# A change to a kernel

A Trainium2 kernel in raw Bass. Each change is traced through the code before it is run; then its result is given, and at the end why.

## The inputs

From the reference program:

~~~python
D_MODEL = 1024
BATCH = 1
SEQ = 2048
DEPTH = 1
CONV_WIDTH = D_MODEL // 2
CONV_KERNEL = 31
SSM_WIDTH = D_MODEL // 2
SSM_GROUP = 16
SSM_GROUPS = SSM_WIDTH // SSM_GROUP
SSM_STATE = 64
FFN_HIDDEN = ((8 * D_MODEL + 3 * 256 - 1) // (3 * 256)) * 256
IN_COLS = 2 * CONV_WIDTH + SSM_WIDTH + 2 * D_MODEL
N_MOD = 6
EPS = 1e-6
DT_MIN = 1e-3
DT_MAX = 1e-1
kernel_name = "hybrid_conv_s5_gated_block"
_drawn_inputs = setup_inputs
def setup_inputs(seed: int = 0) -> dict:
    key = jax.random.key(seed)
    ks = jax.random.split(key, 32)
    f32 = jnp.float32
    L, D, G, P, H = DEPTH, D_MODEL, SSM_GROUPS, SSM_STATE, SSM_GROUP
    def nrm(k, shape, fan_in):
        return jax.random.normal(k, shape, f32) * fan_in ** -0.5
    def gain(k, shape):
        return 1.0 + 0.05 * jax.random.normal(k, shape, f32)
    n_idx = jnp.arange(P, dtype=f32)
    a_re = -0.5 + 0.01 * jax.random.normal(ks[8], (L, G, P), f32)
    a_im = math.pi * n_idx[None, None, :] + 0.01 * jax.random.normal(ks[9], (L, G, P), f32)
    log_dt = jax.random.uniform(ks[10], (L, G), f32, math.log(DT_MIN), math.log(DT_MAX))
    return {
        "x": jax.random.normal(ks[0], (BATCH, SEQ, D), f32),
        "c": jax.random.normal(ks[1], (BATCH, D), f32),
        "w_ada": nrm(ks[2], (L, D, N_MOD * D), D) * 0.5,
        "b_ada": 0.02 * jax.random.normal(ks[3], (L, N_MOD * D), f32),
        "norm1_g": gain(ks[4], (L, D)),
        "w_in": nrm(ks[5], (L, D, IN_COLS), D),
        "conv_w": nrm(ks[6], (L, CONV_KERNEL, CONV_WIDTH), CONV_KERNEL),
        "conv_b": 0.02 * jax.random.normal(ks[7], (L, CONV_WIDTH), f32),
        "conv_ln_g": gain(ks[11], (L, CONV_WIDTH)),
        "conv_ln_b": 0.02 * jax.random.normal(ks[12], (L, CONV_WIDTH), f32),
        "conv_proj": nrm(ks[13], (L, CONV_WIDTH, D), CONV_WIDTH),
        "ssm_a_re": a_re,
        "ssm_a_im": a_im,
        "ssm_b_re": nrm(ks[14], (L, G, P, H), 2 * H),
        "ssm_b_im": nrm(ks[15], (L, G, P, H), 2 * H),
        "ssm_c_re": nrm(ks[16], (L, G, H, P), P),
        "ssm_c_im": nrm(ks[17], (L, G, H, P), P),
        "ssm_d": jax.random.normal(ks[18], (L, SSM_WIDTH), f32),
        "ssm_log_dt": log_dt,
        "ssm_glu": nrm(ks[19], (L, SSM_WIDTH, 2 * D), SSM_WIDTH),
        "w_out": nrm(ks[20], (L, D, D), D),
        "norm2_g": gain(ks[21], (L, D)),
        "w_ffn_in": nrm(ks[22], (L, D, 2 * FFN_HIDDEN), D),
        "w_ffn_out": nrm(ks[23], (L, FFN_HIDDEN, D), FFN_HIDDEN),
        "final_g": gain(ks[24], (D,)),
    }
def setup_inputs(seed=0):
    import zlib
    import numpy as np
    out = dict(_drawn_inputs(seed))
    spreads = {}
    factors = {'b_ada': 3.234,
     'norm1_g': 8.0,
     'conv_b': 8.0,
     'conv_ln_g': 8.0,
     'conv_ln_b': 25.82,
     'ssm_a_re': 64.0,
     'ssm_a_im': 64.0,
     'ssm_b_re': 64.0,
     'ssm_b_im': 64.0,
     'ssm_c_re': 64.0,
     'ssm_c_im': 64.0,
     'ssm_log_dt': 64.0,
     'norm2_g': 3.82}
    for name, (base, spread) in spreads.items():
        noise = np.random.default_rng([zlib.crc32(name.encode()), seed]).standard_normal(out[name].shape)
        drawn = base * np.exp(spread * noise) if base else spread * noise
        out[name] = __import__('jax').numpy.asarray(drawn.astype(out[name].dtype))
    for name, factor in factors.items():
        out[name] = (out[name] * factor).astype(out[name].dtype)
    return out
~~~

## The kernel

This version passes the check below. Parts that the changes do not touch are left out, as marked.

~~~python
from contextlib import ExitStack
import numpy as np
import concourse.bass as bass
from concourse import mybir
ALU = mybir.AluOpType
ACT = mybir.ActivationFunctionType
F32 = mybir.dt.float32
F32R = mybir.dt.float32r
BF16 = mybir.dt.bfloat16
I32 = mybir.dt.int32
P = 128
EPS = 1e-6
class Steps:
    def __init__(self, sem, stages):
        self.sem, self.at, self.names, self.next = sem, {}, dict(stages), {}
# ... lines 16 to 32 left out
def build(nc, x, c, w_ada, b_ada, norm1_g, w_in, conv_w, conv_b, conv_ln_g, conv_ln_b, conv_proj,
# ... lines 34 to 37 left out
    G, NST, HG = ssm_b_re.shape[1:]
    FF = w_ffn_out.shape[1]
    SW = G * HG
# ... lines 41 to 50 left out
    NQ = G // GQ
    GT = P // HG
    HALO = TAPS - 1
    CH = 1024
    HALF = D // 2
    ADA = 8
    SLABS = [(k, h, r) for h in range(2) for r in range(2) for k in range(2)]
    RAW, SPL = 3, 2
    SSM = 4
    assert 2 * NST == P and KC == 4 and KS == 4 and KD == 8 and NQ == 4 and x.shape[0] == 1
    assert KF % 2 == 0 and GT == T
    o_ssm, o_gl = 2 * CW, 2 * CW + SW
    conv_chunks = [[("in", m * P), ("in", CW + m * P)] for m in range(KC)]
    ssm_chunks = [("in", o_ssm + m * P) for m in range(KS)]
    FIRST_CHUNKS = [ssm_chunks + sum(conv_chunks, [])]
    FIRST_CHUNKS += [conv_chunks[0] + ssm_chunks[0:2] + conv_chunks[1] + ssm_chunks[2:4] + conv_chunks[2]
                     + conv_chunks[3]] * (NB - 1)
    WEIGHT_CHUNKS = [("in", o_gl + i * P) for i in range(2 * KD)]
    for p in range(KD // 2):
        WEIGHT_CHUNKS += [("glu", 2 * p * P), ("glu", D + 2 * p * P)]
    WEIGHT_CHUNKS += [("proj", 2 * p * P) for p in range(KD // 2)]
    WEIGHT_CHUNKS += [("out", h, j) for h in range(2) for j in range(KD // 2)]
    WEIGHT_CHUNKS = [first + WEIGHT_CHUNKS for first in FIRST_CHUNKS]
    NW = len(WEIGHT_CHUNKS[0])
    NA = KD + 1
    PIECES = [("mul", 0, 0), ("mul", 0, 1)]
    for k in range(1, NA):
        PIECES += [(op, k, half) for op in ("mul", "add") for half in range(2)]
    PIECE_AT = []
    for part in range(NB):
        if part == 0:
            at = [(0, w) for w in (3, 4, 6, 7, 7, 7, 9, 10, 11, 12, 13, 13, 13, 13)]
            at += [(0, w) for w in (20, 20, 20, 20, 22, 22, 22, 22)] + [(0, w) for w in range(24, 36)]
        else:
            at = [(part - 1, w) for w in range(38, NW)]
            at += [(part, w) for w in range(1, 11)] + [(part, w) for w in range(21, 35)]
        assert len(at) == len(PIECES)
        PIECE_AT.append(at)
    assert NW % RAW == 0 and NW % SPL == 0
    R2 = range(2)
    NG = SEQ // (2 * TB)
    NPAIR = KF
    PRODUCTS = ["B11", "T1", "T2", "B21", "T3", "B22", "T4"]
    WEIGHTS = ["A11", "S1", "S2", "A12", "S3", "S4", "A22"]
    N1 = NG * NPAIR
    KH = KD // 2
    ROWS_FROM = 12
    T_FROM = 2
    OUT = ["M1", "M7", "M2", "M6", "M5", "M3", "M4"]
    KH2 = KF // 2
    NP = 7 * NG
    N2 = NP * KH2
    OW, HR = 4, 7
    QUARTER = {"M1": "a", "M7": "c", "M2": "b", "M6": "c", "M5": "a", "M3": "b", "M4": "d"}
    SUMMED = ["M7", "M6", "M5", "M3"]
    TSUMS = ["T1", "T3", "T2", "T4"]
    B_OF = {"M1": (0, 0), "M2": (1, 0), "M3": (1, 1), "M7": "T3", "M6": "T2", "M5": "T1", "M4": "T4"}
    K_PARTS = [(k, min(k + 3, KF // 2)) for k in range(0, KF // 2, 3)]
    OUT_BANKS = [[7, 0, 2, 4], [1, 3, 5, 6]]
    assert NB == 2 * NG and NPAIR % 2 == 0
    x2_d = nc.dram_tensor("x2_scratch", (SEQ, D), F32).ap()
    hid_d = nc.dram_tensor("hid_scratch", (FF, SEQ), F32).ap()
    tsum_d = nc.dram_tensor("tsum_scratch", (KH2 * P, 4, HALF), F32).ap()
    us_d = nc.dram_tensor("us_scratch", (SW, T, NC), F32).ap()
    ys_d = nc.dram_tensor("ys_scratch", (SW, T, NC), F32).ap()
    wt_d = nc.dram_tensor("wt_scratch", (P, G, P), F32).ap()
    vk_d = nc.dram_tensor("vk_scratch", (P, G, 2, P), F32).ap()
    x_d, out_d = x[0], out[0]
    win_d = w_in[0].rearrange("(k p) n -> p k n", p=P)
    proj_d = conv_proj[0].rearrange("(k p) n -> p k n", p=P)
    glu_d = ssm_glu[0].rearrange("(k p) n -> p k n", p=P)
    wout_d = w_out[0].rearrange("(k p) n -> p k n", p=P)
    fin_d = w_ffn_in[0].rearrange("(k p) n -> p k n", p=P)
    fout_d = w_ffn_out[0].rearrange("(k p) n -> p k n", p=P)
    ada_d = w_ada[0].rearrange("(k p) n -> p k n", p=P)
    with ExitStack() as ctx:
        cursor = [(nc.sbuf_base + 63) // 64 * 64]
        def place(name, shape, dtype=F32, at=None):
            size = int(np.prod(shape[1:])) * (2 if dtype == BF16 else 4)
            off = cursor[0] if at is None else at
            t = nc.alloc_sbuf_tensor_at(name, list(shape), dtype, offset=off)
            if at is None:
# ... lines 133 to 143 stand in the diff
        tr_at = cursor[0]
        tr = [place(f"tr{s}", [P, TB]) for s in range(4)]
        dt_at = cursor[0]
        dt_ = [place(f"dt{s}", [P, TB]) for s in range(4)]
        junk = place("junk", [P, D], BF16)
        g2b = place("g2b", [P, D])
        ident = place("ident", [P, P])
        mean_w = place("mean_w", [P, P])
        unit_at = cursor[0]
        cursor[0] += 384
        zero1, eps1, half_pi, sign, nsign = (place(n, [P, 1], at=unit_at + 32 * i) for i, n in enumerate(
            ("zero1", "eps1", "half_pi", "sign", "nsign")))
        part128 = place("part128", [P, 1], at=unit_at + 352)
        ss, sd, rs, ss2, sd2, rs2 = (place(n, [P, TT], at=unit_at + 160 + 32 * i) for i, n in enumerate(
            ("ss", "sd", "rs", "ss2", "sd2", "rs2")))
        mod = place("mod", [P, 4 * KD])
        vt = place("vt", [P, 6 * KD + 3 * KD + 3 * KC])
        bmod, ng = vt[:, 0:6 * KD], vt[:, 7 * KD:9 * KD]
        cvec = vt[:, 9 * KD:].rearrange("p (a k) -> p a k", a=3)
        scale = [place(f"scale{n}", [P, KD]) for n in range(2)]
        align()
        g1b_at = cursor[0]
        g1b = place("g1b", [P, D])
# ... lines 167 to 175 stand in the diff
        sin_t = place("sin_t", [P, NC + 1, G])
        align()
        kept = cursor[0]
        ssm_at = cursor[0]
        ssm_m = [place(f"ssm_m{s}", [P, CH]) for s in range(SSM)]
        xr = [place(f"xr{s}", [P, HALF], at=ssm_at + s * HALF * 4) for s in range(4)]
        yn_at = cursor[0]
        yn_hi = place("yn_hi", [P, KC, TB], F32R)
        ync_at = cursor[0]
        yn_lo = place("yn_lo", [P, KC, TB], F32R)
        ys_hi = place("ys_hi", [P, KS, TB], F32R)
        yz_at = cursor[0]
        ys_lo = place("ys_lo", [P, KS, TB], F32R)
        mc_at = cursor[0]
        m_hi = place("m_hi", [P, KD, TB], F32R)
        ms_at = cursor[0]
        m_lo = place("m_lo", [P, KD, TB], F32R)
        end_kept = cursor[0]
        xs = place("xs", [P, TT, D])
        uz = place("uz", [P, KS, T, NC], at=yn_at)
        sq = place("sq", [P, KC, TB], at=yn_at)
        yc = place("yc", [P, KC, TB], at=ync_at)
        yz = place("yz", [P, KS, T, NC], at=yz_at)
        sg_c = place("sg_c", [P, KD, TB], at=mc_at)
        sg_s = place("sg_s", [P, KD, TB], at=ms_at)
        cursor[0] = end_kept
# ... lines 202 to 207 stand in the diff
                   "T3": end_kept, "B22": mc_at, "T4": ms_at}
        assert uc_at + 32768 <= kept and ssm_at + 24576 == ync_at and ync_at + 16384 == yz_at
        assert spare_at >= end_kept + 16384
        xc_hi = {n: place(f"xc_hi_{n}", [P, KH, TB], F32R, at=a) for n, a in slot_at.items()}
        xc_lo = {n: place(f"xc_lo_{n}", [P, KH, TB], F32R, at=a + 8192) for n, a in slot_at.items()}
# ... lines 213 to 220 stand in the diff
        fsum4 = tr[2]
        assert spare_at + 4096 <= 229376
        fraw = raw + [place("fraw3", [P, CH], at=g1b_at)]
        fsum = [place(f"fsum{n}", [P, KH * P], at=dt_at + n % 2 * 2048) for n in range(4)]
        row_pair = place("row_pair", [P, 2, D], at=ssm_at)
        tw_at = h_at + 24576
        tw = place("tw", [P, 4, HALF], at=tw_at)
        ow_at = [tw_at, tw_at + 4096, ssm_at, ssm_at + 4096]
        ow_hi = [place(f"ow_hi{n}", [P, HALF], F32R, at=a) for n, a in enumerate(ow_at)]
        ow_lo = [place(f"ow_lo{n}", [P, HALF], F32R, at=a + 2048) for n, a in enumerate(ow_at)]
        quarter_at = {"a": h_at, "b": ssm_at + 8192, "c": uc_at, "d": mc_at}
        quarter = {n: place(f"quarter_{n}", [P, KH2, TB], at=a) for n, a in quarter_at.items()}
        rest = KH2 * TB * 4
        assert rest <= 24576 and rest + 8192 <= 32768 and len(fw_at) == HR
        hid_hi = [place(f"hid_hi{n}", [P, TB], F32R, at=a) for n, a in enumerate(fw_at)]
        hid_lo = [place(f"hid_lo{n}", [P, TB], F32R, at=a + 2048) for n, a in enumerate(fw_at)]
        vsum = place("vsum", [P, TT, HALF], at=slot_at["T3"])
        wsum = place("wsum", [P, TT, HALF], at=slot_at["T3"] + 8192)
        x3_at = [a + rest + i * 4096 for a in (uc_at, ssm_at + 8192, mc_at) for i in R2] + [tr_at, tr_at + 4096]
        x3 = [[place(f"x3_{half}{i}", [P, D], at=x3_at[4 * half + i]) for i in range(TT)] for half in R2]
        fgb = place("fgb", [P, D], at=dt_at)
        xg = quarter["a"]
        def early(at, end, *buffers):
            cursor[0] = at
            made = [place(*b) for b in buffers]
            assert cursor[0] <= end, (buffers[0][0], cursor[0], end)
            return made
        nv_rows = 6 * KD + 3 * KD + 3 * KC
        jarg, jtmp, nat_v, nat_a, nat_w, iota_i, iota_f, cx = early(
            ssm_at, yn_at, ("jarg", [P, 2, T + 1, G]), ("jtmp", [P, T + 1, G]), ("nat_v", [nv_rows, P]),
            ("nat_a", [2 * G, P]), ("nat_w", [KC * TAPS, P]), ("iota_i", [P, NC + 1], I32),
            ("iota_f", [P, NC + 1]), ("cx", [P, 2, 4, P]))
        nat_b = early(tr_at, tr_at + 16384, ("nat_b0", [G, 2, NST, HG]), ("nat_b1", [G, 2, NST, HG]))
        vm, = early(ync_at, mc_at, ("vm", [P, G, T + 1, HG]))
        ktmp, = early(wst_at, spare_at, ("ktmp", [P, NC + 1, G]))
        wm, = early(ms_at, end_kept, ("wm", [P, G, T, HG]))
        sv, jexp, jer, jei, b1, ptmp, modrow, zc, dvec, ddiag, zt, one_row, turns = early(
            mc_at, ms_at, ("sv", [P, 12, G]), ("jexp", [P, T + 1, G]), ("jer", [P, T + 1, G]),
            ("jei", [P, T + 1, G]), ("b1", [P, G, HG]), ("ptmp", [P, G, HG]), ("modrow", [4, HALF]),
            ("zc", [P, KD, 7]), ("dvec", [HG, G]), ("ddiag", [HG, G, HG]), ("zt", [P, P]),
            ("one_row", [P, 7]), ("turns", [P, 2]))
        kst, = early(ms_at, end_kept, ("kst", [HG, G, T, HG]))
        ada = [place(f"ada{s}", [P, KD // 2, HALF], at=a) for s, a in enumerate(
            (ync_at, ync_at + 8192, ync_at + 16384, ms_at, ms_at + 8192, turn_at, turn_at + 8192, h_at))]
        acc = place("acc", [P, D], at=spare_at)
        cact = vt[:, 6 * KD:7 * KD]
        ada_part = g2b
        bank = [ctx.enter_context(nc.psum_tensor(f"bank{i}", [P, 512], F32)) for i in range(8)]
        Z, Q = [0, 1, 2, 3], [4, 5, 6, 7]
        def sem(name):
            return ctx.enter_context(nc.semaphore(name))
        R = range
        norm_act = ["ns0", "ns1", "ns2", "ns3", "nsd"]
        norm_dve = ["nms", "nr", "nx0", "nx1", "nx2", "nx3"]
        h_steps = [f"h{k}" for k in R(KD)]
        h_act = [n for k in R(KD) for n in (f"hh{k}", f"h{k}")]
        h_dve = [f"hl{k}" for k in R(KD)]
        GY, GE = [8] * NB, [13] * NB
        pair = lambda p: (2 * p, 2 * p + 1)
        gl = lambda lo, hi: [f"gl{i}" for i in R(lo, hi)]
        TURN = [[0, 1, 2], [3, 4, 5], [6, 7], []]
        MADE = ["g1", "sh2", "sc2", "g2"]
        by_row = lambda b: MADE[b][0] == "g"
        ad = lambda b: ["ad0", "ad1"] if by_row(b) else ["ad0"]
        def pe_steps(b):
            ssm_in_ = lambda *ms: [f"us{m}" for m in ms]
            conv_in = lambda *ms: [f"u{a}{m}" for m in ms for a in "ag"]
            quarters = [f"S{q}" for q in R(NQ)]
            if b == 0:
                names = ssm_in_(*R(KS)) + conv_in(0) + ["ct0", "ct1"] + [f"wt{n}" for n in R(8)] + conv_in(1, 2, 3)
                names += [f"kk{n}" for n in R(8)] + quarters
            else:
                names = conv_in(0) + ssm_in_(0, 1) + conv_in(1) + ssm_in_(2, 3) + conv_in(2) + quarters + conv_in(3)
            names += gl(0, GY[b])
            for q in R(NQ):
                names += [f"Y{q}", f"gl{GY[b] + q}"]
            names += gl(GY[b] + NQ, 2 * KD)
            for p in R(KD // 2):
                ln, zb = [["ln1"], ["ln2"], [], []][p], [f"zb{m}" for m in pair(p)]
                names += [f"za{m}" for m in pair(p)] + (ln + zb if b else zb + ln)
# ... lines 301 to 394 left out
        raw_in = [sem(f"raw_in{s}") for s in R(RAW)]
# ... lines 396 to 410 left out
        wsum_done, whi_done, wlo_done = sem("wsum_done"), sem("whi_done"), sem("wlo_done")
# ... lines 412 to 478 left out
        def _(dve):
# ... lines 480 to 498 left out
            def angles(sines, cosines, tmp, angle, n, name):
                flat = lambda a: a.rearrange("p a b -> p (a b)")
                steps = iota_f[:, 0:n].unsqueeze(2).broadcast_to([P, n, G])
                link(v.tensor_tensor(sines, steps, angle.unsqueeze(1).broadcast_to([P, n, G]), ALU.mult))
# ... lines 503 to 555 left out
            link(v.tensor_copy(sv[:, 0:2, :].rearrange("p a g -> p (a g)"), bank[0][:, 0:2 * G]))
# ... lines 557 to 560 left out
            link(v.tensor_tensor(jexp[:], iota_f[:, 0:T + 1].unsqueeze(2).broadcast_to([P, T + 1, G]),
                                 lg.unsqueeze(1).broadcast_to([P, T + 1, G]), ALU.mult))
# ... lines 563 to 598 left out
            def by_h(a):
                return a.unsqueeze(2).broadcast_to([P, G, HG])
# ... lines 601 to 622 left out
            link(v.tensor_tensor(sin_t[:], iota_f[:].unsqueeze(2).broadcast_to([P, NC + 1, G]),
                                 ph.unsqueeze(1).broadcast_to([P, NC + 1, G]), ALU.mult), "angles")
# ... lines 625 to 638 left out
            def skip_term():
                link(v.tensor_tensor(ddiag[:], ident[0:HG, 0:HG].unsqueeze(1).broadcast_to([HG, G, HG]),
                                     dvec[:].unsqueeze(2).broadcast_to([HG, G, HG]), ALU.mult))
# ... lines 642 to 654 left out
            link(v.tensor_copy(mag_k[:, :, 1:], mag_t[:].unsqueeze(2).broadcast_to([P, G, NC])))
# ... lines 656 to 682 left out
            def mixers(b, last=False):
# ... lines 684 to 718 left out
                v.tensor_copy(wst[:, :, 0], carry[:]).then_inc(*vec.step(b, "in"))
# ... lines 720 to 738 left out
                v.tensor_copy(carry[:], wst[:, :, NC]).then_inc(*vec.step(b, "last"))
# ... lines 740 to 751 left out
                v.tensor_tensor(ctmp[:], ctmp[:], sin_t[:, NC, :], ALU.mult)\
                    .then_inc(*vec.step(b, "dc1"))
                v.tensor_tensor(carry[:], carry[:], cos_t[:, NC, :], ALU.mult).then_inc(*vec.step(b, "dc2"))
                wait_self(b, "dc2")
                v.tensor_tensor(carry[:], carry[:], ctmp[:], ALU.subtract).then_inc(*vec.step(b, "dc3"))
# ... lines 757 to 1057 left out
        def _(act):
# ... lines 1059 to 1092 left out
            for n, src in enumerate((ssm_a_re[0], ssm_a_im[0])):
                for half in R(2):
                    act.dma_start(nat_a[n * G:(n + 1) * G, half * NST:(half + 1) * NST], src).then_inc(poles_in, 16)
# ... lines 1096 to 1110 left out
            s.activation(mag_t[:], sv[:, 4, :], ACT.Exp, scale=float(T)).then_inc(*scal.step("pro", "m8"))
# ... lines 1112 to 1165 left out
            def mixers(b, next_x, row, which, last=False):
# ... lines 1167 to 1235 left out
                exchange(ctmp[:], carry[:], carry_in)
# ... lines 1237 to 1554 left out
        def _(pe):
# ... lines 1556 to 1601 left out
            for n in R(2):
                turned = bank[4 + n][:].rearrange("p (g h) -> p g h", h=HG)
                for h in R(HG):
                    ins = t.transpose(turned[:, :, h], nat_b[n][:, :, :, h].rearrange("g a p -> g (a p)"),
                                      ident[0:G, 0:G])
# ... lines 1607 to 1638 left out
            def mixers(b, last=False):
                chunk = [0]
                def next_chunk():
                    chunk[0] += 1
                    pe.wait_ge(split_done, RAW + b * NW + chunk[0])
                    return (chunk[0] - 1) % SPL
                def layer(name, ws, first_col, width, kt, xh, xl):
                    wait_bank(b, name)
                    hi = w_hi[ws][:].rearrange("p (k n) -> p k n", n=width)
                    lo = w_lo[ws][:].rearrange("p (k n) -> p k n", n=width)
# ... lines 1649 to 1758 left out
                for f in R(2):
                    for j in R(KD // 2):
# ... lines 1761 to 1763 left out
                        for kk in R(2):
                            k = 2 * j + kk
                            for i in R(TT):
# ... lines 1767 to 1771 left out
                                t.matmul(dst, m_hi[:, k, cols], w_hi[slot][:, wcols], start=(k == 0), stop=False)
                                t.matmul(dst, m_lo[:, k, cols], w_hi[slot][:, wcols], start=False, stop=False)
                                ins = t.matmul(dst, m_hi[:, k, cols], w_lo[slot][:, wcols], start=False,
# ... lines 1775 to 1859 left out
        def _(pool):
# ... lines 1861 to 1872 left out
            g.memset(carry[:], 0.0).then_inc(x2_out[3], 1)
# ... lines 1874 to 1903 left out
            for b in R(NB):
                for w in R(NW):
                    pool.wait_ge(raw_in[w % RAW], 16 * (b * (NW // RAW) + w // RAW + 1))
                    if w >= SPL:
                        pool.wait_ge(*chunk_used[b][w - SPL])
                    elif b:
                        pool.wait_ge(*chunk_used[b - 1][NW - SPL + w])
                    src, hi, lo = raw[w % RAW], w_hi[w % SPL], w_lo[w % SPL]
# ... lines 1912 to 1961 left out
        def _(sp):
# ... lines 1963 to 1966 left out
            def load_small():
# ... lines 1968 to 1977 left out
                sp.dma_start(vk_d[:, :, 1, :], zt[:].unsqueeze(1).broadcast_to([P, G, P])).then_inc(zeros_in, 16)
# ... lines 1979 to 1997 left out
            def load(b, n, key):
                dst = raw[n % RAW]
# ... lines 2000 to 2008 left out
                sp.dma_start(d, src).then_inc(raw_in[n % RAW], 16)
# ... lines 2010 to 2041 left out
            def load_pair(q):
                for up in R(2):
# ... lines 2044 to 2046 left out
                    elif r < RAW:
# ... lines 2048 to 2170 left out
~~~

## The check

Each version is built for the chip and then run in the instruction-level simulator with its race detector on. The run must end, and the outputs must be finite and agree with the reference within bounds. A version can fail by a data race, a semaphore race, a deadlock, NaN or inf, wrong values, a read of memory that it has not written, or a refusal by the build. The simulator fills memory that was never written with NaN and refuses most reads of bytes that still belong to an earlier tile. The race detector takes semaphore waits and drains, with what follows from them, as order. Queue order serves between TensorE's matmuls and transposes, except in the row-tile case below; on another engine it does not order a compute instruction's write after an earlier compute instruction's read, whatever the distance. It also counts as data races, when nothing orders them, two engines on one PSUM bank and 32-partition quadrant, reads included; two matmuls from different row tiles of one tiling mode into one bank and quadrant; and two Pool instructions in which different Q7 cores both read or both write the same 16 partitions, the cores being counted from each operand's start partition. A wait on an engine's compute instruction covers its earlier compute instructions. Most reads of SBUF or PSUM bytes last written under another tensor's name are refused, padding included.

## Change 1, to the kernel above

~~~diff
--- before.py
+++ after.py
@@ -133,11 +133,14 @@
                 cursor[0] = (off + size + 63) // 64 * 64
             return t
         def align():
-            cursor[0] += (raw_at - cursor[0]) % 512
+            cursor[0] += (h_at - cursor[0]) % 512
         raw_at = cursor[0]
         raw = [place(f"raw{s}", [P, CH]) for s in range(RAW)]
-        w_hi = [place(f"w_hi{s}", [P, CH], F32R) for s in range(SPL)]
-        w_lo = [place(f"w_lo{s}", [P, CH], F32R) for s in range(SPL)]
+        split_at = cursor[0]
+        w_at = [split_at + 64, split_at + 4096 + 128, split_at + 2 * 4096 + 256, split_at + 3 * 4096 + 320]
+        w_hi = [place(f"w_hi{s}", [P, CH], F32R, at=w_at[s]) for s in range(SPL)]
+        w_lo = [place(f"w_lo{s}", [P, CH], F32R, at=w_at[SPL + s]) for s in range(SPL)]
+        cursor[0] = split_at + 2 * SPL * 4096 + 384
         h_at = cursor[0]
         h_hi = place("h_hi", [P, KD, TB], F32R)
         h_lo = place("h_lo", [P, KD, TB], F32R)
@@ -167,9 +170,6 @@
         uc_at = cursor[0]
         uc = place("uc", [P, KC, HALO + TB])
         cwt = place("cwt", [P, KC, TAPS])
-        carry = place("carry", [P, G])
-        ctmp = place("ctmp", [P, G])
-        mag_t = place("mag_t", [P, G])
         mag_k = place("mag_k", [P, G, NC + 1])
         turn_at = cursor[0]
         cos_t = place("cos_t", [P, NC + 1, G])
@@ -202,6 +202,9 @@
         u8 = place("u8", [P, G, NC])
         wst_at = cursor[0]
         wst = place("wst", [P, G, NC + 1])
+        carry = place("carry", [P, G])
+        ctmp = place("ctmp", [P, G])
+        mag_t = place("mag_t", [P, G])
         align()
         spare_at = cursor[0]
         slot_at = {"B11": uc_at, "T1": uc_at + 16384, "T2": ssm_at + 8192, "B21": ssm_at + 24576,
@@ -213,8 +216,7 @@
         xs2 = place("xs2", [P, TT, D], at=slot_at["T1"])
         stage = [[place(f"stage{kh}{c}", [P, KH, TB], at=h_at + (2 * kh + c) * 8192) for c in R2]
                  for kh in R2]
-        fw_at = [spare_at, yz_at, yz_at + 4096, raw_at + RAW * 4096, raw_at + RAW * 4096 + 8192,
-                 raw_at + RAW * 4096 + 4096, raw_at + RAW * 4096 + 12288]
+        fw_at = [spare_at, yz_at, yz_at + 4096, w_at[0], w_at[2], w_at[1], w_at[3]]
         fw_hi = [place(f"fw_hi{i}", [P, KH * P], F32R, at=a) for i, a in enumerate(fw_at)]
         fw_lo = [place(f"fw_lo{i}", [P, KH * P], F32R, at=a + 2048) for i, a in enumerate(fw_at)]
         fcopy, fsum2 = (place(n, [P, TB], at=dt_at + (2 + i) * 2048) for i, n in enumerate(("fcopy", "fsum2")))
~~~

### Trace

1. Hunks in order. (a) `align()` takes its residue from `h_at`. `w_hi`/`w_lo` get explicit offsets `w_at`, 64 to 320 bytes of skew, and the cursor is set to `split_at + 2 * SPL * 4096 + 384`. (b) `carry`, `ctmp`, `mag_t` leave the area after `cwt`. (c) They are placed after `wst`, before `align()` and `spare_at`. (d) The last four entries of `fw_at` become `w_at[0], w_at[2], w_at[1], w_at[3]`. No instruction, semaphore or bank changes.

2. Do the four split buffers overlap? CH = 1024, so each takes 4096 bytes. From `split_at`: w_hi0 64..4160, w_hi1 4224..8320, w_lo0 8448..12544, w_lo1 12608..16704. The new cursor is 16384+384 = 16768, so `h_at` starts past all of them. raw2 ends at `split_at`. The indices `w_at[s]` and `w_at[SPL + s]` are 0,1 and 2,3. Disjoint, and all at multiples of 64, which suits 4-byte elements.

3. Do `fw_hi`/`fw_lo` still lie over the same buffers as before? The old offsets from raw_at+RAW*4096 were 0, 8192, 4096, 12288, being w_hi0, w_lo0, w_hi1, w_lo1. The new list has that order. Each holds 2048+2048 bytes (KH*P = 512 fp32), exactly the 4096 of one split buffer; `hid_hi`/`hid_lo` have the same size. The pairing of old owner and new owner is kept, so a wait written for w_hi0's last reader still covers fw 3.

4. Is `h_at` known when `align` runs? `align()` is a closure, and the printed calls, before `g1b_at`, before `kept` and before `spare_at`, come after `h_at = cursor[0]`. Formerly h_at − raw_at was 28672 = 56*512, so both residues were equal; now it is 29056, and the residue follows `h_at`. Distances from `h_at` up to `g1b_at` and `uc_at` therefore stay as they were.

5. The `uc_at` area, with TB = 512, T = 8, NC = 64, G = 32. uc is 4*542*4 = 8672, rounded to 8704; cwt 496, rounded to 512; so `mag_k` starts at 9216 (was 9600). It takes 8320: `turn_at` 17536 (was 17920), sin_t 25856, end 34176. Aligned, `kept` = uc_at+34304 (was 34816). The assert `uc_at + 32768 <= kept` holds.

6. Do the overlays there meet a new tensor because of the 384-byte slide? B11 lo 8192..16384 still covers the uc tail, cwt and mag_k. T1's first slice 16384..18432 covers mag_k and cos_t in both versions; its low part's first slice 24576..26624 covers cos_t and sin_t in both. xs2's 4096-byte rows meet the same pairs. quarter c ends at 22528, and x3 22528..26624 meets cos_t and sin_t as before. ada5 and ada6 go by `turn_at` and end at 33920, below kept. No pair is new.

7. The new home: u8 is 8192 bytes, wst 8320, so `carry` sits at end_kept+16512, ctmp at 16640, mag_t at 16768, end 16896 = 33*512. `align()` adds nothing. Previously 16512 was rounded to 16896, so these bytes were padding and `spare_at` keeps its distance from end_kept.

8. Who else writes 16512..16896? `xs` is 16384 long from end_kept; T3 hi/lo, and vsum with wsum, end at 16384. `ktmp` from `wst_at` is 8320 and ends exactly at carry. `kst` and `wm` stop by end_kept. `acc` and fw 0 start at `spare_at`. Nothing printed reaches the three tensors.

9. Lifetimes: `g.memset(carry[:], 0.0)` writes carry before `wst[:, :, 0]` is copied from it; `v.tensor_copy(carry[:], wst[:, :, NC])` touches disjoint bytes. `mag_t` is written by the Exp and read by the mag_k copy. The prologue's ktmp in wst cannot clobber them. All accesses go by name, so their waits are as before, and the former overlap with B11 is gone. Some waits are in lines left out, but no edge was removed.

10. Space: +384 before `h_at`, −512 at `kept`, 0 at `spare_at`. The top falls by 128 bytes, so `spare_at + 4096 <= 229376` holds if it held before. The asserts `ssm_at + 24576 == ync_at` and `spare_at >= end_kept + 16384` are relative and hold.

11. Weighing: the riskiest placement is carry directly behind `wst` and `ktmp`, closed by 65*32*4 = 8320 and by xs ending at 16384. The second, the `fw_at` reordering, is closed by the old offsets' order. No fault is found; a hidden use of the old address formula is the only residue. The forecast is a pass.

Verdict before the run: it passes the check (chance of passing: 94 in 100).

### Result

The version passed the check. It also gave the right result on a Trainium2 chip.

## Why change 1 passed

A near version failed with a data race:

~~~text
RaceCondition: Single-core race (core 0)
WRITE(fw_hi4_141) without proper synchronization with prior op READ(w_hi1_53) which is PE instruction #5344, but this WRITE is only synchronized with PE instructions through #5321.
Prior Instruction I-14844 :  PE Matmult out=[dt.float32@bank7_set:[[512, 128], [1, 512]]] in=[dt.float32r@w_hi1_53_set+512:[[1024, 128], [1, 512]], dt.float32r@m_lo_105_set+3968:[[4096, 128], [1, 128]]] start_tensor_calc=False stop_tensor_calc=False tile_size=(128, 128) tile_position=(0, 0) 
[cut]
~~~

From that version to this one:

~~~diff
--- before.py
+++ after.py
@@ -138,7 +138,7 @@
         raw = [place(f"raw{s}", [P, CH]) for s in range(RAW)]
         split_at = cursor[0]
-        w_hi = [place(f"w_hi{s}", [P, CH], F32R, at=split_at + s * 4096 + 64 * (s + 1)) for s in range(SPL)]
-        w_lo = [place(f"w_lo{s}", [P, CH], F32R, at=split_at + (SPL + s) * 4096 + 64 * (s + 3) + 64)
-                for s in range(SPL)]
+        w_at = [split_at + 64, split_at + 4096 + 128, split_at + 2 * 4096 + 256, split_at + 3 * 4096 + 320]
+        w_hi = [place(f"w_hi{s}", [P, CH], F32R, at=w_at[s]) for s in range(SPL)]
+        w_lo = [place(f"w_lo{s}", [P, CH], F32R, at=w_at[SPL + s]) for s in range(SPL)]
         cursor[0] = split_at + 2 * SPL * 4096 + 384
         h_at = cursor[0]
@@ -217,6 +217,5 @@
         stage = [[place(f"stage{kh}{c}", [P, KH, TB], at=h_at + (2 * kh + c) * 8192) for c in R2]
                  for kh in R2]
-        fw_at = [spare_at, yz_at, yz_at + 4096, raw_at + RAW * 4096, raw_at + RAW * 4096 + 8192,
-                 raw_at + RAW * 4096 + 4096, raw_at + RAW * 4096 + 12288]
+        fw_at = [spare_at, yz_at, yz_at + 4096, w_at[0], w_at[2], w_at[1], w_at[3]]
         fw_hi = [place(f"fw_hi{i}", [P, KH * P], F32R, at=a) for i, a in enumerate(fw_at)]
         fw_lo = [place(f"fw_lo{i}", [P, KH * P], F32R, at=a + 2048) for i, a in enumerate(fw_at)]
~~~

The easiest place to break is the reuse of the split buffers by the `fw` tiles. `fw_at = [spare_at, yz_at, yz_at + 4096, w_at[0], w_at[2], w_at[1], w_at[3]]` puts each of the last four exactly on one skewed buffer: 2048 + 2048 bytes over 4096. So a wait for that buffer's last reader covers the whole tile.

The near version had the same split-buffer addresses but kept `raw_at + RAW * 4096 + 8192` for tile 4. From `split_at`, `fw_hi4` then filled 8192..10240, while `w_hi1` filled 4224..8320: 128 shared bytes. The matmul in the message reads `w_hi1` from element 512 for 512 elements, bytes 6272..8320, so it touches them. The `fw_hi4` write was ordered only through PE #5321, and the read is #5344. Tile 4 belongs over `w_lo0`; likely its wait covered slot 0's last reader and not slot 1's later one, but the wait lines are left out.

The rule comes from the check and the message: an overwrite by another engine needs a wait reaching the earlier read. The Trainium skill's overview agrees that unsynchronized access by independent engines to the same memory is a real hazard.

The moved `carry`, `ctmp` and `mag_t` fill former padding, 16512..16896 from `end_kept`.

The trace in hindsight. Step 3 decided it: each `fw` tile stays over its old owner, and step 2 shows those owners disjoint. Step 11 is false in "the `fw_at` reordering": the owner order is unchanged, `w_hi0`, `w_lo0`, `w_hi1`, `w_lo1`, as step 3 itself says; only the skew entered. The other recounted numbers hold, among them 16768, 34304, 33920, 16896 and the net 128 bytes. Step 3's remark on waits and step 9 rest on left-out lines. The result settles for this version both those waits and the residue named in step 11, a hidden use of the old address formula. Step 11 ranked `carry` first, while the near version broke at the `fw` tiles.

To carry over. When buffers that later tiles overlay by address are skewed or moved, recompute each overlay in bytes against every old buffer, and check that it touches only those whose last accesses its waits cover.
